# A change to a kernel

A Trainium2 kernel in raw Bass. Each change is traced through the code before it is run; then its result is given, and at the end why.

## The inputs

From the reference program:

~~~python
D_MODEL = 1024
BATCH = 1
SEQ = 256
DEPTH = 2
CHUNK = 64
EPS = 1e-6
ROPE_BASE = 10000.0
RET_HEADS = 4
RET_DIM = 128
RET_VDIM = 128
ATT_HEADS = 8
ATT_DIM = 64
ATT_LEFT_CHUNKS = 8
REL_CLIP = 128
REL_SIZE = CHUNK - 1 + REL_CLIP + 1
SB_HEADS = 16
SB_DIM = 64
SB_BLOCK = 128
N_EXPERTS = 16
N_GROUPS = 4
TOP_K = 2
D_EXPERT = 512
N_EVEN = (DEPTH + 1) // 2
N_ODD = DEPTH // 2
RET_W = RET_HEADS * RET_DIM
RET_VW = RET_HEADS * RET_VDIM
ATT_W = ATT_HEADS * ATT_DIM
EVEN_IN = 2 * RET_W + 2 * RET_VW + 3 * ATT_W
EVEN_MIX = RET_VW + ATT_W
EVEN_SPLITS = (RET_W, 2 * RET_W, 2 * RET_W + RET_VW, 2 * RET_W + 2 * RET_VW,
               2 * RET_W + 2 * RET_VW + ATT_W, 2 * RET_W + 2 * RET_VW + 2 * ATT_W)
SB_W = SB_HEADS * SB_DIM
ODD_IN = 3 * SB_W
HEAD_DIM = 64
ROPE_DIM = HEAD_DIM // 4
ROPE_THETA = 500000.0
Q_BLOCK = 128
FOX_HEADS = D_MODEL // (2 * HEAD_DIM)
NSA_HEADS = D_MODEL // (2 * HEAD_DIM)
NSA_KV_GROUPS = 2
NSA_HPG = NSA_HEADS // NSA_KV_GROUPS
def setup_inputs(seed=0):
    out = dict(first_inputs(seed))
    for name, value in second_inputs(seed + 1).items():
        if name != "x":
            out[name + "_2"] = value
    return out
def setup_inputs(seed=0):
    import zlib
    import numpy as np
    out = dict(_drawn_inputs(seed))
    spreads = {}
    factors = {'att_q_norm_g': 8.0,
     'att_k_norm_g': 3.837,
     'ev_cmp_pos_k_2': 29.431,
     'ev_cmp_pos_v_2': 4.089,
     'od_lambda_2': 8.0,
     'od_subln_g_2': 64.0,
     'att_rel_bias': 3.241}
    for name, (base, spread) in spreads.items():
        noise = np.random.default_rng([zlib.crc32(name.encode()), seed]).standard_normal(out[name].shape)
        drawn = base * np.exp(spread * noise) if base else spread * noise
        out[name] = __import__('jax').numpy.asarray(drawn.astype(out[name].dtype))
    for name, factor in factors.items():
        out[name] = (out[name] * factor).astype(out[name].dtype)
    return out
~~~

## The kernel

This version passes the check below. Parts that the changes do not touch are left out, as marked.

~~~python
import concourse.bass as bass
from concourse import mybir
from contextlib import ExitStack
import numpy as np
F32 = mybir.dt.float32
F32R = mybir.dt.float32r
I32 = mybir.dt.int32
ALU = mybir.AluOpType
ACT = mybir.ActivationFunctionType
AX = mybir.AxisListType
S, D = 256, 1024
TB = S // 128
KD = D // 128
CHUNK = 64
RET_HEADS, RET_DIM = 4, 128
ATT_HEADS = 8
HD = 64
EXPERTS, GROUPS, PER_GROUP, D_EXP = 16, 4, 4, 512
D_FF = 2816
EVEN_IN, ODD_IN, EV_IN, OD_IN = 3584, 3072, 2848, 3072
# ... lines 21 to 23 left out
RING = 3
TILE = 2048
SPLITS = 3
# ... lines 27 to 29 left out
FFN_STEPS = D_FF // FFN_STEP
PASSES = GROUPS
# ... lines 32 to 34 left out
MEM_ORDER = [("k", 0), ("v", 0), ("v", 1), ("k", 1)]
EVEN_ORDER = [0, 1, 4, 5, 2, 6, 3]
PASS_TILES = 6 * PER_GROUP
EV_ORDER = [3, 4, 5, 0, 1, 2]
class Count:
    def __init__(self, sem, at=0):
        self.sem, self.at, self.n = sem, at, 0
    def up(self):
        self.n += 1
        return self.sem, 1
    def now(self):
        return self.sem, self.at + self.n
class Plan:
    def __init__(self):
        self.tiles, self.chunks, self.turns, self.splits = [], [], {}, []
# ... lines 50 to 54 left out
    def tile(self, user="pe", split=True):
# ... lines 56 to 59 left out
            t["order"] = self.pe_tiles
# ... lines 61 to 78 left out
        self.chunks.append(dict(q=len(self.chunks), tile=tile, ready=ready, evac=evac, done=self.evac[evac]))
        return len(self.chunks) - 1
    def turn(self, name, items):
        self.turns[name] = (self.n_turns, items)
        self.n_turns += items
def make_plan():
    p = Plan()
    st = {"ada": [], "mem": []}
# ... lines 87 to 97 left out
    def ada(count):
        for _ in range(count):
            j = len(st["ada"])
            st["ada"].append(p.tiles_of(2, user="sum" if j in SUMMED else "ada"))
# ... lines 102 to 104 left out
    def mem():
        st["mem"].append(p.tile(user="mem"))
# ... lines 107 to 117 left out
    for l in range(2):
        p.turn(f"mem{l}", KD)
    p.turn("a0h1", KD)
    for j in range(7):
        group("even_in", "act")
        ada(ADA_EVEN.count(j))
    ada(ADA_A0)
    for j in range(2):
# ... lines 126 to 132 stand in the diff
        group("odd_in", "act", then=mem if j == 1 else lambda: None)
        ada(1 <= j <= ADA_ODD)
# ... lines 135 to 141 stand in the diff
            st["cmp"] = p.tiles_of(2, split=False)
        group("ev_in", "act", min(512, EV_IN - 512 * j))
    p.turn("b0sparse", 8)
    p.turn("b0forget", 8)
    proj("ev_out", D, "dve")
    mem()
# ... lines 148 to 159 left out
def build(nc, a, out):
    plan, st = make_plan()
    tiles, chunks, turns = plan.tiles, plan.chunks, plan.turns
    ctx = ExitStack()
    with ctx:
# ... lines 165 to 176 left out
        X = sb("x_state", [128, TB, D])
        NB = sb("normed", [128, TB, D])
        PR = sb("projected", [128, TB * EVEN_IN])
        QK = sb("qk_features", [128, 16, S])
        AUX = sb("aux", [128, 3072])
# ... lines 182 to 186 left out
        CS = sb("constants", [128, a["consts"].shape[1]])
        GM = sb("feature_gains", [128, 12, KD])
        MOD = sb("modulation", [128, 2, 48])
        SCL = sb("gain_times_scale", [128, 4, KD])
# ... lines 191 to 195 left out
        RW = sb("router_w", [128, KD, EXPERTS])
        RB = sb("router_b", [128, EXPERTS])
        SCR = sb("scratch", [128, 8, 384])
        ST = sb("small", [128, 320])
        VAR = sb("variance", [128, 32])
        ROOT = sb("root", [128, 32])
        RSD = sb("reciprocal_root", [128, 32])
        SS = sb("square_sums", [128, 8])
        PART = sb("partial_variance", [128, 4])
        EPS_ = sb("epsilon", [128, 1])
# ... lines 206 to 219 left out
        ident, ones = CS[:, 0:128], CS[:, 256:384]
        before = CS[:, 128:256]
        strict = CS[:, 128:512]
        upto = CS[:, 512:640]
        after = CS[:, 640:768]
# ... lines 225 to 236 left out
        bias = AUX[:, :].rearrange("p (h n) -> p h n", h=ATT_HEADS)
        HT = QK[:, 0:8, :]
# ... lines 239 to 246 left out
        PS = ctx.enter_context(nc.psum_tensor("banks", [128, 8, 512], F32))
        B = [PS[:, i, :] for i in range(8)]
# ... lines 249 to 254 left out
        high_ready, split_ready = sem("weights_high_ready"), sem("weights_split")
# ... lines 256 to 260 left out
        copied = {"act": sem("chunk_taken_by_act"), "dve": sem("chunk_taken_by_dve")}
        ada_used, ada_copied, ada_summed = sem("ada_weights_used"), sem("ada_strips_copied"), sem("ada_summed")
        mem_used, mem_taken = sem("mem_weights_used"), sem("mem_keys_values_taken")
        mod_ready = sem("mod_in_psum")
        mod_taken = sem("mod_taken")
        c_loaded = sem("c_and_a_chunk_loaded")
        turned = sem("transposed")
        turn_taken = [sem("transposed_taken_by_act"), sem("transposed_taken_by_dve")]
# ... lines 269 to 273 left out
        squares = sem("squares_summed")
        var_ready, root_ready, normed = sem("variance_ready"), sem("root_ready"), sem("normed")
        x_ready, consts_made = sem("x_ready"), sem("constants_made")
# ... lines 277 to 296 left out
        scales_ready, gains_loaded, b1_mixed = sem("scales_ready"), sem("gains_loaded"), sem("b1_mixed")
        ask_act, told_act = sem("asked_of_act"), sem("done_by_act")
        plan_ready = sem("routing_ready")
        router_ready = sem("router_products")
# ... lines 301 to 305 left out
        NAMES = ["silu", "hidden", "turned", "turned_high", "turned_split", "y_high", "y_taken", "scattered", "multiplied", "added",
                 "used"]
        moe = {n: sem("moe_" + n) for n in NAMES[:-1]}
# ... lines 309 to 323 left out
        rows_high, rows_by_vector = sem("token_rows_high"), sem("token_rows_by_vector")
        PRR, SCRR, AUXR, NBR = [rounded(name, n) for name, n in (("projected", 5632), ("scratch", 3072), ("aux", 3072),
                                                                 ("normed", TB * D))]
        YH = PRR[:, 0:4096]
        YL = [SCRR[:, 0:2048], AUXR[:, 0:2048]]
        NH = [SCRR[:, 2048:3072], AUXR[:, 2048:3072]]
        NL = [NBR[:, tb * D:(tb + 1) * D] for tb in range(TB)]
        CHOSEN = PRR[:, 4096:4352].rearrange("p (t n) -> p t n", t=TB)
        SEL = CHOSEN.bitcast(F32)
# ... lines 333 to 338 stand in the diff
        FUS = [PR[:, 1536 + 256 * i:1792 + 256 * i] for i in range(2)]
        HHL = PARTS[:, 0:4096].rearrange("p (i k n) -> p k i n", i=2, k=KD)
        FHH, FHL = PARTS[:, 4096:4608], PARTS[:, 4608:5120]
        def slot(n):
            return W[:, n % RING, :]
# ... lines 344 to 352 left out
            s = tiles[n]["split"]
            return [ap.rearrange("p (k n) -> p k n", k=k) for ap in (high(s), low(s))]
        HIGH_AHEAD, LOW_AHEAD = {"a0": (4, 5), "b0": ()}, {"a0": (4, 6), "b0": ()}
        PASS_ORDER = [("g", 0), ("u", 0), ("g", 1), ("u", 1), ("d", 0), ("g", 2), ("u", 2), ("d", 1),
# ... lines 357 to 382 left out
        class Pairs:
# ... lines 384 to 398 left out
            def item(self, i, P):
                name = self.name
                kind, p, b = name[:2], i, 0
# ... lines 402 to 476 left out
        def _(eng):
# ... lines 478 to 490 left out
            def load(n, src):
                for i in range(2):
                    free(n, i)
                    load_half(n, i, src)
# ... lines 495 to 498 left out
            def ada(count=1):
# ... lines 500 to 509 left out
                eng.wait_ge(weights_used, tiles[plan.splits[s]]["order"] + 1)
# ... lines 511 to 513 left out
            def mem():
                kind, l = MEM_ORDER[loaded_mems[0]]
                load(st["mem"][loaded_mems[0]], a[{"k": "ca_wk_2", "v": "ca_wv_2"}[kind]][l])
                loaded_mems[0] += 1
            def stream(name, w):
                for j, (ts, _) in enumerate(st[name]):
                    group(ts, w[j])
            mats = {"g": "exp_w_gate", "u": "exp_w_up", "d": "exp_w_down"}
            def expert_source(l, kind, group, e, half):
                w = a[mats[kind]][l].rearrange("(g e) i x p n -> g e i x p n", e=PER_GROUP)
                return w[group, e, half]
# ... lines 525 to 542 stand in the diff
                eng.wait_ge(plan_ready, 2 * l + 1)
                over = eng.value_load(FLAG[0:1, 0:1], min_val=0, max_val=1)
                group = eng.value_load(FLAG[0:1, 1:2], min_val=0, max_val=GROUPS - 1)
                with eng.If(over == 1):
                    eng.wait_ge(split_ready, 2 * (tiles[base + PASSES * PASS_TILES + SPLITS - 1]["split"] + 1))
                    for i, (kind, e) in enumerate(PASS_ORDER):
                        for half in range(2):
                            n = 2 * i + half
                            if n >= RING:
                                eng.wait_ge(ovf[l]["used"], n - RING + 1)
# ... lines 553 to 556 left out
            def feed_forward(l):
                base = st[f"ffn{l}"]
# ... lines 559 to 563 left out
                first_split = tiles[base]["split"]
                if tiles[base - 1]["user"] == "mem":
                    eng.wait_ge(mem_used, tiles[base - 1]["order"] + 1)
                with eng.Fori(0, (FFN_STEPS - 1) // 2) as it:
                    for j in range(6):
                        n = base + 2 + j
                        src = source(j % 3, it * 2 + 1 + j // 3)
# ... lines 571 to 627 left out
        def _(eng):
# ... lines 629 to 636 left out
                eng.wait_ge(split_ready, 2 * (tiles[n]["split"] + 1))
# ... lines 638 to 652 left out
            def stay_busy(bank, count):
                for _ in range(count):
                    eng.matmul(B[bank][:, :], FILL[:, :], FILL[:, :].unsqueeze(1).to_broadcast([128, 4, 128]),
                               start=True, stop=True, skip_group_check=True)
            def turn(name, source, busy=()):
                first, items = turns[name]
                for i in range(items):
                    x = first + i
                    if i >= 4 and busy:
                        stay_busy(4, busy[i - 4])
                    if x >= 4:
                        eng.wait_ge(turn_taken[x % 2], (x - 4) // 2 + 1)
                    for tb in range(TB):
                        mm = eng.transpose(B[x % 4][:, tb * 128:(tb + 1) * 128], source(i, tb), ident)
                    mm.then_inc(*trn.up())
            def turns_taken(name):
                first, items = turns[name]
                for e in range(2):
                    eng.wait_ge(turn_taken[e], (first + items) // 2)
# ... lines 672 to 719 left out
                              (high(tiles[t]["split"])[:, 0:4 * n], low(tiles[t]["split"])[:, 0:4 * n])]
# ... lines 721 to 730 left out
            def project(name, width=lambda j: 512, between=lambda j: None, fresh=None, halfway=lambda j: None):
                for j, (ts, qs) in enumerate(st[name]):
                    group(ts, qs, width(j), None if j else fresh, lambda: halfway(j))
                    between(j)
            def ada_part(j, i, bank):
                if j in IN_SPLITS:
                    n = IN_SPLITS.index(j)
                    if i == 0:
                        eng.wait_ge(chunk_loaded[n], 16 + 32)
                    w = (IN_HIGH, IN_LOW)[i][:, (len(st["even_in"]) * 2 - 3 + n) % SPLITS, :]
                else:
                    t = st["ada"][j][i]
                    loaded(t)
                    w = slot(t)
                w = w.rearrange("p (k n) -> p k n", k=4)
                for k in range(4):
                    mm = eng.matmul(B[bank][32 * k:32 * (k + 1), :], CF[:, 4 * i + k:4 * i + k + 1].to_broadcast([128, 32]),
                                    w[:, k, :], start=i == 0, stop=i == 1, skip_group_check=True)
                mm.then_inc(ada_used, 1)
            def ada_parts(j, bank):
                for i in range(2):
                    ada_part(j, i, bank)
            def modulate(j, bank, after=0, at=0):
                acc, bank = ACC[j % 2], B[bank]
                if j in SUMMED:
                    column = ones[:, 0:1]
                    eng.wait_ge(ada_summed, 2 * (tiles[st["ada"][j][1]]["order"] + 1))
                else:
                    column = one_in_32
                    eng.wait_ge(ada_copied, STRIPS.index(j) + 1)
                if after:
                    eng.wait_ge(mod_taken, after)
                if (j % 12) // 2 in (2, 5):
                    mm = eng.matmul(bank[:, :], column.to_broadcast([128, 128]), acc, start=True, stop=True)
                else:
                    for i in range(4):
                        mm = eng.matmul(bank[:, at + i:at + i + 1], acc[:, i * 128:(i + 1) * 128], column,
                                        start=True, stop=True)
                mm.then_inc(mod_ready, 1)
# ... lines 770 to 785 left out
            def turn_normed(name, busy=()):
                normed_n[0] += 1
                eng.wait_ge(normed, normed_n[0])
                turn(name, lambda i, tb: NB[:, tb, i * 128:(i + 1) * 128], busy)
# ... lines 790 to 978 left out
            def scatter(m, taken, sources):
                for c in range(4):
                    h, tb = c // 2, c % 2
                    backs = [BACK[:, back * S + tb * 128:back * S + (tb + 1) * 128] for back, _ in sources]
                    for i, (_, y) in enumerate(sources):
                        eng.matmul(B[4 + c][:, :], backs[i], YH[:, y * D + h * 512:y * D + (h + 1) * 512],
                                   start=i == 0, stop=False)
                    if c == 0:
                        eng.wait_ge(m["y_taken"], taken)
                    for i, (_, y) in enumerate(sources):
# ... lines 989 to 1001 stand in the diff
                eng.matmul(B[7][:, 4:8], ones, hot[:, 0, :], start=True, stop=False)
                eng.matmul(B[7][:, 4:8], before, hot[:, 1, :], start=False, stop=True)
                eng.matmul(B[7][:, 8:12], ones, hot[:, 0, :], start=True, stop=False)
                eng.matmul(B[7][:, 8:12], ones, hot[:, 1, :], start=False, stop=True).then_inc(router_ready, 1)
# ... lines 1006 to 1013 stand in the diff
                combine_weights()
                stay_busy(0, 6)
                eng.wait_ge(mod_taken, 16 + 8 * l)
                first_split = tiles[base]["split"]
                with eng.Fori(0, PASSES) as p:
                    def wait_tile(i):
                        eng.wait_ge(split_ready, p * 2 * PASS_TILES + 2 * (first_split + i + 1))
                        return high(first_split + i), low(first_split + i)
                    experts_pass(moe, p + PASSES * l, p + 5 * l, wait_tile, False)
# ... lines 1023 to 1118 left out
                            mm.then_inc(feature_turned, 2)
                    features_wait(RET_HEADS)
# ... lines 1121 to 1134 stand in the diff
            turn_normed("a1h1", (2, 2, 2, 2))
            def in_odd(j):
                if 2 <= j:
                    modulate(14 + j, 2 + j % 2, 13 + j)
# ... lines 1139 to 1142 left out
            eng.wait_ge(mod_taken, 20)
            P1 = pview(ODD_IN)
            eng.wait_ge(copied["act"], chunks[st["odd_in"][-1][1][-1]]["done"])
# ... lines 1146 to 1148 left out
            def stick_scores(t):
# ... lines 1150 to 1152 left out
                for to, keys, asks in ((slice(0, 256), slice(0, 128), slice(0, 256)),
                                       (slice(256, 384), slice(128, 256), slice(128, 256))):
                    for e in range(2):
                        rows = slice(HD * e, HD * (e + 1))
# ... lines 1157 to 1160 left out
            for t in range(STICKS + 2):
# ... lines 1162 to 1173 left out
                if t >= 2:
# ... lines 1175 to 1180 left out
                    for e in range(2):
                        h, rows = 2 * (t - 2) + e, slice(HD * e, HD * (e + 1))
                        v = [P1[:, jb, 2048 + HD * h:2048 + HD * (h + 1)] for jb in range(TB)]
                        eng.matmul(B[6][rows, 0:256], v[0], A[:, e, 0:256], start=True, stop=False)
                        mm = eng.matmul(B[6][rows, 128:256], v[1], A[:, e, 256:384], start=False, stop=True)
                    mm.then_inc(stick_valued, 1)
                if t in (2, 4, 6, 8):
                    modulate(19 + t // 2, 7, 19 + t // 2)
# ... lines 1189 to 1198 stand in the diff
            HC = ST[:, 0:60]
            def sparse_source(i, tb):
# ... lines 1201 to 1297 left out
                s0, f0 = tiles[base]["split"], FFN_STEPS * l
# ... lines 1299 to 1364 left out
        def _(eng):
# ... lines 1366 to 1375 left out
            def splits(end):
                while at_split[0] < end:
                    s = at_split[0]
                    at_split[0] += 1
                    t = tiles[plan.splits[s]]
                    for i in range(2):
                        eng.wait_ge(w_loaded[t["slot"]][i], t["loaded"])
                        if s >= SPLITS and i == 0:
                            eng.wait_ge(weights_used, tiles[plan.splits[s - SPLITS]]["order"] + 1)
                        eng.activation(half_of(high(s), i, t["size"]), half_of(slot(t["n"]), i, t["size"]), ACT.Copy)\
                           .then_inc(high_ready, 1)
# ... lines 1387 to 1391 left out
            def take_turned(name, dst, affine=None, split=False):
                first, items = turns[name]
                for i in range(items):
                    x = first + i
                    if x % 2 == 0:
                        eng.wait_ge(turned, x + 1)
                        if affine is None or affine(i) is None:
                            ins = eng.activation(dst(i), B[x % 4][:, 0:S], ACT.Copy)
                        else:
                            g, s = affine(i)
                            if s is None:
                                ins = eng.activation(dst(i), B[x % 4][:, 0:S], ACT.Copy, scale=g)
                            else:
                                ins = eng.activation(dst(i), B[x % 4][:, 0:S], ACT.Identity, scale=g, bias=s)
                        ins.then_inc(turn_taken[0], 1)
                    if split and i % 2 == 1:
                        high_features(i - 1, 2, (x + 1) // 2)
# ... lines 1409 to 1423 left out
                    last = min(end, tiles[ts[1]]["split"] + 3)
# ... lines 1425 to 1428 left out
            sq, warmed = [0], [0]
            def warm(function):
                warmed[0] += 1
                eng.activation(WARM[:, warmed[0] - 1:warmed[0]], EPS_[:, :], function)
            def square(dst, src, at):
                sq[0] += 1
                eng.activation(dst, src, ACT.Square, accum_out=SS[:, at:at + 1]).then_inc(squares, 1)
# ... lines 1436 to 1442 left out
            def norm_x(n):
                warm(ACT.Sqrt)
                for tb in range(TB):
                    if n:
                        eng.wait_ge(x_ready, 2 * n - 1 + tb)
                    elif tb == 0:
                        eng.wait_ge(x_loaded, 16)
                    square(NB[:, tb, :], X[:, tb, :], tb)
                    if n:
                        eng.wait_ge(squares, sq[0])
                        eng.activation(ROOT[:, tb:tb + 1], SS[:, tb:tb + 1], ACT.Sqrt, scale=1.0 / D, bias=EPS_[:, :])\
                           .then_inc(root_ready, 1)
# ... lines 1455 to 1460 stand in the diff
                eng.wait_ge(squares, sq[0])
                eng.activation(ROOT[:, to:to + 1], SS[:, sums:sums + 1], ACT.Sqrt, scale=1.0 / D,
                               bias=PART[:, part:part + 1]).then_inc(root_ready, 1)
            def norm_rows(places):
                seen = set()
                for i, (bank, h, tb, ready) in enumerate(places):
# ... lines 1467 to 1487 left out
            def norm_project(name, done):
                qs = [(q, j, tb) for j, (_, pair_) in enumerate(st[name]) for tb, q in enumerate(pair_)]
                warm(ACT.Sqrt)
                for j, (ts, _) in enumerate(st[name]):
                    splits(tiles[ts[1]]["split"] + 3)
                norm_rows(chunk_places(qs))
                norm_new_x(done)
            def await_ask():
                asked[0] += 1
                eng.wait_ge(ask_act, asked[0])
# ... lines 1498 to 1568 left out
            def experts_pass(m, P, G, l, y, used_at, high_at, exact):
# ... lines 1570 to 1615 left out
                eng.wait_ge(m["used"], used_at(2 * PLACE["d", 3] + 1))
                for h in range(2):
# ... lines 1618 to 1636 stand in the diff
                        for x in range(2):
                            eng.wait_ge(w_loaded[t["slot"]][x], t["loaded"] + p * (16 * PASS_TILES // RING))
                            if x == 0:
                                eng.wait_ge(weights_used, p * PASS_TILES + (t["order"] - SPLITS + 1))
                            eng.activation(half_of(high(t["split"]), x), half_of(slot(t["n"]), x), ACT.Copy)\
# ... lines 1642 to 1648 left out
            def feature(i):
                return HT[:, i, :]
            def copy_ada(j, bank):
                eng.wait_ge(ada_used, 2 * (STRIPS.index(j) + 1))
                eng.activation(ACC[j % 2], B[bank][:, :], ACT.Copy).then_inc(ada_copied, 1)
            def take_mem(m, halves):
                kind, l = MEM_ORDER[m]
# ... lines 1656 to 1679 left out
            end = tiles[st["even_in"][-1][0][1]]["split"] + 1
# ... lines 1681 to 1686 left out
                last = min(end, tiles[ts[1]]["split"] + 3)
# ... lines 1688 to 1711 left out
            def in_a0(t):
# ... lines 1713 to 1718 left out
                if t <= 3:
                    copy_ada(10 + t, 6)
                if t == 3:
                    eng.wait_ge(ada_used, 2 * (STRIPS.index(IN_SPLITS[-1]) + 1))
            copy_ada(9, 6)
            attention(Pairs("a0", P0), HIGH_AHEAD["a0"], in_a0)
# ... lines 1725 to 1737 stand in the diff
            take_project("odd_in", lambda j, tb: P1[:, tb, j * 512:(j + 1) * 512],
                         tiles[st["odd_in"][-1][0][1]]["split"] + 1)
            take_turned("a1qk", lambda i: QK[:, i, :], lambda i: (HD ** -0.5, None) if i < 8 else None)
            eng.preload_act_table_set("natural_log_exp_and_others")
            for t in range(STICKS + 3):
                if t < STICKS:
                    eng.wait_ge(stick_scored, t + 1)
                    g = stick_logs_at(t)
                    eng.activation(g, stick_banks(t), ACT.Abs).then_inc(*done.up())
                    eng.wait_ge(*done.now())
                    eng.activation(g, g, ACT.Exp, scale=-1.0).then_inc(*done.up())
                    eng.wait_ge(*done.now())
                    eng.activation(g, g, ACT.Ln, bias=1.0).then_inc(stick_log, 1)
# ... lines 1751 to 1755 left out
                if 2 <= t < STICKS + 2:
                    eng.wait_ge(stick_valued, t - 1)
                    eng.activation(HH[:, t - 2, :], B[6][:, 0:S], ACT.Copy).then_inc(stick_high, 1)
# ... lines 1759 to 1767 stand in the diff
            P2 = pview(EV_IN)
            first_split = tiles[st["ev_in"][0][0][0]]["split"]
            for j, (ts, qs) in enumerate(st["ev_in"]):
                lo = 512 * EV_ORDER[j]
                splits(first_split + (4, 6, 8, 10, 11, 12)[j])
                if j == 4:
                    eng.wait_ge(gates_summed, 1)
                    eng.activation(CT, B[2][:, 0:S], ACT.Copy).then_inc(gates_copied, 1)
                if j == 5:
                    eng.wait_ge(cmp_dve, 4)
                    eng.activation(ST[:, 60:120], ST[:, 60:120], ACT.Tanh, scale=0.7978845608028654).then_inc(cmp_act, 1)
# ... lines 1779 to 1797 left out
            for e in range(2):
                rows = slice(HD * e, HD * (e + 1))
# ... lines 1800 to 1810 left out
                s = tiles[st[f"caq{l}"][0]]["split"]
# ... lines 1812 to 1820 left out
            def feed_forward(l):
# ... lines 1822 to 1824 left out
                splits(tiles[st[f"caq{l}"][0]]["split"] + 5)
                base, f0 = tiles[st[f"ffn{l}"]], FFN_STEPS * l
# ... lines 1827 to 1859 left out
                end = tiles[st[f"ffn{l}"] + 3 * FFN_STEPS - 1]["order"] + 1
# ... lines 1861 to 1885 left out
        def _(eng):
            vec = Count(vec_done)
            V = eng.tensor_tensor
            told, roots, sqn = [0], [0], [0]
            def settle():
                eng.wait_ge(*vec.now())
# ... lines 1892 to 1894 left out
            def wide(ap, *shape):
                return ap.to_broadcast(list(shape))
# ... lines 1897 to 1900 left out
            def splits(end):
                while at_split[0] < end:
                    s = at_split[0]
                    at_split[0] += 1
                    n = plan.splits[s]
                    for i in range(2):
                        eng.wait_ge(high_ready, 2 * s + i + 1)
                        low_half(s, n, i, tiles[n]["size"])
# ... lines 1909 to 1912 left out
            def take_turned(name, dst, affine=None, split=False):
# ... lines 1914 to 1937 left out
            def normalise(src):
# ... lines 1939 to 1942 left out
                ins.then_inc(normed, 1)
            def norm_x():
                sqn[0] += TB
                for tb in range(TB):
                    roots[0] += 1
                    eng.wait_ge(root_ready, roots[0])
                    eng.reciprocal(RSD[:, tb:tb + 1], ROOT[:, tb:tb + 1]).then_inc(*vec.up())
# ... lines 1950 to 1963 stand in the diff
                        tmp = PR[:, (q % 4) * 512:(q % 4 + 1) * 512]
                        V(tmp, B[4 + q % 4][:, :], GB[:, gate, j * 512:(j + 1) * 512], ALU.mult).then_inc(copied["dve"], 1)
# ... lines 1966 to 1971 stand in the diff
            taken = copied["dve"]
            def low_parts(count, gain=None, first=0):
# ... lines 1974 to 1990 left out
            def add_normed(gain, places, done, new=True):
                seen = set()
                for i, (bank, h, tb) in enumerate(places):
# ... lines 1994 to 1997 left out
                    to = slice(h * 512, (h + 1) * 512)
                    V(NB[:, tb, to], B[bank][:, :], GB[:, gain, to], ALU.mult).then_inc(taken, 1)
                    if tb in seen:
# ... lines 2001 to 2005 left out
                        for x in range(2):
                            to = slice(x * 512, (x + 1) * 512)
# ... lines 2008 to 2026 left out
                splits(tiles[st[name][1][0][1]]["split"] + 3)
# ... lines 2028 to 2119 left out
            def copy_ada(j, bank):
                eng.wait_ge(ada_used, 2 * (STRIPS.index(j) + 1))
                eng.tensor_copy(ACC[j % 2], B[bank][:, :]).then_inc(ada_copied, 1)
# ... lines 2123 to 2128 left out
                    acc, t = ACC[j % 2], tiles[st["ada"][j][k // 4]]
# ... lines 2130 to 2144 left out
            def ada_take(j, bank, at=0):
                l, i = j // 12, j % 12
                if i == 4:
                    eng.wait_ge(gates_loaded, 16 * (l + 1))
                eng.wait_ge(mod_ready, j + 1)
                bank, to = B[bank], MOD[:, l, 4 * i:4 * i + 4]
                ada_taken[0] += 1
                if i // 2 in (2, 5):
                    g = GB[:, int(i // 2 == 5), (i % 2) * 512:(i % 2 + 1) * 512]
                    V(g, bank[:, :], g, ALU.add).then_inc(mod_taken, 1)
                else:
                    V(to, bank[:, at:at + 4], ABF[:, l, 4 * i:4 * i + 4], ALU.add).then_inc(mod_taken, 1)
                if i in (3, 9):
                    n = 2 * l + i // 6
                    eng.wait_ge(mod_taken, ada_taken[0])
                    at = 8 + 24 * (i // 6)
                    eng.scalar_tensor_tensor(out=SCL[:, n, :], in0=MOD[:, l, at:at + 8], scalar=1.0, in1=GM[:, n, :],
                                             op0=ALU.add, op1=ALU.mult).then_inc(scales_ready, 1)
            def route(l):
# ... lines 2164 to 2193 left out
                V(hot, mark, wide(gid.unsqueeze(2), 128, TB, GROUPS), ALU.is_equal).then_inc(groups_chosen, 1)
                base, rest = ST[:, 232:234], ST[:, 234:236]
                eng.tensor_scalar(base, gid, 8.0, float(SLOTS), ALU.add, ALU.mult).then_inc(*vec.up())
                settle()
                eng.tensor_scalar(rest, base, -1.0, float(SLOTS * (GROUPS - 1)), ALU.mult, ALU.add).then_inc(*vec.up())
                G = [SCR[:, tb, 0:64].rearrange("p (g j i) -> p g j i", g=4, j=4) for tb in range(TB)]
                E = [SCR[:, 2 + tb, 0:64].rearrange("p (g j i) -> p g j i", g=4, j=4) for tb in range(TB)]
                other = [wide(v4(sel)[:, tb].unsqueeze(2), 128, 4, 4, 4) for tb in range(TB)]
# ... lines 2202 to 2209 stand in the diff
                eng.tensor_reduce(pos, rk, AX.X, ALU.add).then_inc(*vec.up())
                settle()
                late, slot_in = ST[:, 230:232], ST[:, 236:238]
                eng.scalar_tensor_tensor(out=late, in0=pos, scalar=float(SLOTS), in1=rest, op0=ALU.is_ge, op1=ALU.mult)\
                   .then_inc(*vec.up())
                V(slot_in, pos, base, ALU.add).then_inc(*vec.up())
# ... lines 2216 to 2325 left out
            def add_scattered(m, l, n0):
                for c in range(4):
# ... lines 2328 to 2332 left out
                    eng.wait_ge(m["multiplied"], n)
                    xs = X[:, tb, h * 512:(h + 1) * 512]
# ... lines 2335 to 2352 stand in the diff
                        t = tiles[first["n"] + i]
                        for x in range(2):
                            eng.wait_ge(high_ready, p * 2 * PASS_TILES + (2 * t["split"] + x + 1))
                            low_half(t["split"], t["n"], x)
                    experts_pass(moe, p + PASSES * l, p + 5 * l, p,
                                 lambda i: p * PASS_TILES + (first["order"] + i + 1), low_at, False)
# ... lines 2359 to 2365 left out
            def feature(i):
# ... lines 2367 to 2389 left out
            def in_even(j):
# ... lines 2391 to 2404 left out
                if j == 3:
                    eng.wait_ge(a0_squared, 4)
                    for x in range(2):
                        for tb in range(TB):
                            to = 16 * tb + 8 * x
# ... lines 2410 to 2428 left out
            def in_a0(t):
# ... lines 2430 to 2439 left out
                if t == 1:
                    for i in range(2):
                        parts[0] += 2
                        eng.wait_ge(features_high, parts[0])
                        hl, hh = [ap[:, 2 * i:2 * i + 2, :].rearrange("p k n -> p (k n)") for ap in (HL, HH)]
                        V(hl, B[2 + i][:, :], hh.bitcast(F32), ALU.subtract).then_inc(features_split, 2)
# ... lines 2446 to 2455 stand in the diff
            def in_odd(j):
                if j >= 2:
                    ada_take(14 + j, 2 + j % 2)
            eng.tensor_scalar(minus_upto, before, 1.0, None, ALU.subtract).then_inc(*vec.up())
            eng.tensor_scalar(minus_ones, ones, -1.0, None, ALU.mult).then_inc(*vec.up())
            eng.tensor_copy(stick_ident, ident).then_inc(*vec.up())
            eng.tensor_scalar(stick_mask, strict, 1.0, 2.0 ** 100, ALU.subtract, ALU.mult).then_inc(*vec.up())
# ... lines 2463 to 2467 left out
            for t in range(STICKS + 3):
# ... lines 2469 to 2474 left out
                if 2 <= t < STICKS + 2:
                    eng.wait_ge(stick_high, t - 1)
                    V(HL[:, t - 2, :], B[6][:, 0:S], HH[:, t - 2, :].bitcast(F32), ALU.subtract).then_inc(stick_split, 1)
                if t < STICKS:
                    ada_steps(2)
                if t in (2, 4, 6, 8):
# ... lines 2481 to 2489 stand in the diff
            P2 = pview(EV_IN)
            ANG, N_, CSB = SCR[:, 0, 0:32], SCR[:, 0, 32:64], SCR[:, 4, 0:32]
# ... lines 2492 to 2646 left out
                s = tiles[st[f"caq{l}"][0]]["split"]
# ... lines 2648 to 2654 left out
                splits(tiles[st[f"caq{l}"][0]]["split"] + 5)
# ... lines 2656 to 2823 left out
    lead, (rows, columns) = w.shape[:-2], w.shape[-2:]
    blocks, steps = columns // width, rows // (256 * tiles)
    w = w.reshape(lead + (tiles, 2, steps, 128, blocks, width))
    at = len(lead)
    order = tuple(range(at)) + tuple(at + i for i in (4, 0, 1, 3, 2, 5))
# ... lines 2829 to 2851 left out
    rows = [g("norm1_g")[0], g("norm2_g")[0], g("norm1_g")[1], g("norm2_g")[1]]
# ... lines 2853 to 2863 left out
    at = np.clip(np.arange(S)[:, None] - np.arange(S)[None, :], -(CHUNK - 1), 128) + CHUNK - 1
# ... lines 2865 to 2881 left out
~~~

## The check

Each version is built for the chip and then run in the instruction-level simulator with its race detector on. The run must end, and the outputs must be finite and agree with the reference within bounds. A version can fail by a data race, a semaphore race, a deadlock, NaN or inf, wrong values, a read of memory that it has not written, or a refusal by the build. The simulator fills memory that was never written with NaN and refuses most reads of bytes that still belong to an earlier tile.

## Change 1, to the kernel above

~~~diff
--- before.py
+++ after.py
@@ -126,7 +126,7 @@
         ada(j)
         group("even_out", "dve")
     ada(ADA_OUT - 1)
-    p.turn("a0h2", KD)
+    p.turn("a0raw", 4)
     experts(0)
     p.turn("a1h1", KD)
     for j in range(6):
@@ -135,7 +135,7 @@
     p.turn("a1qk", 16)
     ada(ADA_A1)
     proj("odd_out", D, "dve")
-    p.turn("a1h2", KD)
+    p.turn("a1raw", 4)
     experts(1)
     for j in EV_ORDER:
         if j == EV_ORDER[-1]:
@@ -333,6 +333,8 @@
         SLOT_ROWS = PR[:, 5640:6664]
         BACK = PRR[:, 4352:5632]
         WSL = PR[:, 5632:5636]
+        RWG = PR[:, 6664:6792].rearrange("p (k n) -> p k n", k=KD)
+        ROUTER_SHIFT = PR[:, 6792:6808]
         FSG = [PR[:, 256 * i:256 * (i + 1)] for i in range(2)]
         FHE = PR[:, 512:1024]
         FGS = [PR[:, 1024 + 256 * i:1280 + 256 * i] for i in range(2)]
@@ -525,18 +527,17 @@
             def experts(l):
                 base = st[f"moe{l}"]
                 first_split = tiles[base]["split"]
-                for n in range(base - RING, base):
-                    if "split" in tiles[n]:
-                        eng.wait_ge(split_ready, 2 * tiles[n]["split"] + 2)
-                    else:
-                        eng.wait_ge({"ada": ada_used, "mem": mem_used}[tiles[n]["user"]], tiles[n]["order"] + 1)
-                with eng.Fori(0, PASSES) as g:
+                for i, (kind, e) in enumerate(PASS_ORDER):
+                    for half in range(2):
+                        load(base + 2 * i + half, expert_source(l, kind, 0, e, half))
+                with eng.Fori(0, PASSES - 1) as g:
                     for i, (kind, e) in enumerate(PASS_ORDER):
                         for half in range(2):
                             n = base + 2 * i + half
-                            src = expert_source(l, kind, g, e, half)
+                            src = expert_source(l, kind, g + 1, e, half)
+                            done = 2 * (first_split + 2 * i + half - RING + PASS_TILES)
                             for x in range(2):
-                                eng.wait_ge(split_ready, 2 * (first_split + 2 * i + half - RING) + x + 1 + g * 2 * PASS_TILES)
+                                eng.wait_ge(split_ready, done + x + 1 + g * 2 * PASS_TILES)
                                 load_half(n, x, src)
             def overflow(l):
                 base = st[f"moe{l}"]
@@ -989,13 +990,36 @@
                         mm = eng.matmul(B[4 + c][:, :], backs[i], YL[h][:, y * 512:(y + 1) * 512],
                                         start=False, stop=i == len(sources) - 1)
                     mm.then_inc(m["scattered"], 1)
+            def shift_products(l):
+                for k in range(KD):
+                    mm = eng.matmul(B[2][:, 0:EXPERTS], MOD[:, l, 24 + k:25 + k].to_broadcast([128, 128]), RW[:, k, :],
+                                    start=k == 0, stop=k == KD - 1)
+            def turn_raw(tb, first, rows):
+                eng.wait_ge(x_ready, rows)
+                for h in range(2):
+                    for k in range(4):
+                        at = (4 * h + k) * 128
+                        mm = eng.transpose(B[first + h][:, k * 128:(k + 1) * 128], X[:, tb, at:at + 128], ident)
+                    mm.then_inc(*trn.up())
             def route(l):
-                for tb in range(TB):
+                eng.wait_ge(scales_ready, 3 * l + 3)
+                normed_n[0] += TB
+                turn_raw(0, 2, 4 * l + 1)
+                if l == 0:
+                    ada_part(15, 0, 6)
+                    eng.wait_ge(mod_taken, 15)
+                turn_raw(1, 0, 4 * l + 2)
+                seen = turns[f"a{l}raw"][0] // 2
+                for tb, taken in enumerate(turn_taken):
                     for k in range(KD):
-                        mm = eng.matmul(B[6][:, tb * 16:(tb + 1) * 16], HT[:, k, tb * 128:(tb + 1) * 128], RW[:, k, :],
+                        if k % 4 == 0:
+                            eng.wait_ge(taken, seen + k // 4 + 1)
+                        mm = eng.matmul(B[4][:, tb * 16:(tb + 1) * 16], HT[:, k, tb * 128:(tb + 1) * 128], RWG[:, k, :],
                                         start=(k == 0), stop=(k == KD - 1))
-                mm.then_inc(router_ready, 1)
-                stay_busy(0, 5)
+                    mm.then_inc(router_ready, 1)
+                if l == 0:
+                    ada_part(15, 1, 6)
+                stay_busy(0, 0 if l == 0 else 5)
                 hot = ST[:, 256:264].rearrange("p (t g) -> p t g", t=TB)
                 eng.wait_ge(groups_chosen, l + 1)
                 eng.matmul(B[7][:, 0:4], before, hot[:, 0, :], start=True, stop=True)
@@ -1006,8 +1030,10 @@
             def experts(l):
                 route(l)
                 base = st[f"moe{l}"]
-                stay_busy(0, 8)
-                eng.wait_ge(rows_by_vector, 5 * l + 1)
+                if l == 0:
+                    modulate(15, 7, at=260)
+                stay_busy(0, 2 if l == 0 else 4)
+                eng.wait_ge(rows_by_vector, 6 * l + 2)
                 gather(5 * l)
                 turn_rows(5 * l)
                 eng.wait_ge(plan_ready, 2 * l + 2)
@@ -1121,14 +1147,13 @@
             attention(Pairs("a0", P0), in_a0)
             eng.wait_ge(mod_taken, 13)
             eng.wait_ge(out_split, PAIR_OUTS["a0"])
-            eo = [q for _, qs in st["even_out"] for q in qs]
-            project("even_out", halfway=lambda j: modulate(14, 1, at=4) if j else ada_parts(14, 0))
-            eng.wait_ge(copied["dve"], chunks[eo[1]]["done"])
-            ada_parts(15, 6)
-            eng.wait_ge(mod_taken, 15)
-            turn_normed("a0h2")
-            turns_taken("a0h2")
-            modulate(15, 7, at=260)
+            def within_out(j):
+                if j == 0:
+                    ada_parts(14, 0)
+                    shift_products(0)
+                else:
+                    modulate(14, 1, at=4)
+            project("even_out", halfway=within_out)
             experts(0)
             eng.wait_ge(moe["multiplied"], 2)
             mem_steps(16, [half_of(B[5], i, 512) for i in range(2)])
@@ -1189,10 +1214,7 @@
             stay_busy(0, 11)
             eng.wait_ge(mod_taken, 24)
             eng.wait_ge(stick_split, STICKS)
-            project("odd_out")
-            stay_busy(0, 13)
-            turn_normed("a1h2")
-            turns_taken("a1h2")
+            project("odd_out", halfway=lambda j: None if j else shift_products(1))
             experts(1)
             P2 = pview(EV_IN)
             LF = ST[:, 0:256].rearrange("p (t n) -> p t n", t=TB)
@@ -1455,6 +1477,19 @@
                 if not n:
                     eng.wait_ge(squares, sq[0])
                     take_root(SS, TB, D)
+            def norm_and_take_raw(l):
+                warm(ACT.Sqrt)
+                for tb in range(TB):
+                    eng.wait_ge(x_ready, 4 * l + 1 + tb)
+                    square(NB[:, tb, :], X[:, tb, :], tb)
+                    eng.wait_ge(squares, sq[0])
+                    eng.activation(ROOT[:, tb:tb + 1], SS[:, tb:tb + 1], ACT.Sqrt, scale=1.0 / D, bias=EPS_[:, :])\
+                       .then_inc(root_ready, 1)
+                    if tb == 0:
+                        for h in range(2):
+                            eng.wait_ge(turned, turns[f"a{l}raw"][0] + h + 1)
+                            eng.activation(HT[:, 4 * h:4 * h + 4, 0:128], B[2 + h].rearrange("p (k n) -> p k n", k=4), ACT.Copy)\
+                               .then_inc(turn_taken[0], 1)
             def root_of(sums, part, to):
                 roots[0] += 1
                 eng.wait_ge(var_ready, roots[0])
@@ -1618,19 +1653,24 @@
                     ins = eng.activation(YH[:, bass.ds(y * D + h * 512, 512)], B[h][:, :], ACT.Copy)
                 ins.then_inc(m["y_high"], 1)
             def experts(l):
+                first = tiles[st[f"moe{l}"]]
                 for tb in range(TB):
-                    ins = eng.activation(NH[tb], NB[:, tb, :], ACT.Copy)
-                ins.then_inc(rows_high, 1)
-                first = tiles[st[f"moe{l}"]]
-                splits(first["split"] + SPLITS)
-                eng.wait_ge(router_ready, 2 * l + 1)
-                eng.activation(ST[:, 0:32], B[6][:, 0:32], ACT.Sigmoid).then_inc(*told.up())
+                    eng.wait_ge(normed, 3 * l + tb + 3)
+                    eng.activation(NH[tb], NB[:, tb, :], ACT.Copy).then_inc(rows_high, 1)
+                    if tb == 0:
+                        warm(ACT.Sigmoid)
+                await_ask()
+                eng.activation(ST[:, 0:32], ST[:, 0:32], ACT.Sigmoid).then_inc(*told.up())
+                if l == 0:
+                    copy_ada(15, 6)
+                splits(first["split"] + 2)
                 take_rows(5 * l)
                 take_gathered(5 * l, l, 0)
                 eng.wait_ge(xg_taken, 36 * l + 4)
                 high_gathered(0)
-                eng.wait_ge(rows_by_vector, 5 * l + 5)
+                eng.wait_ge(rows_by_vector, 6 * l + 6)
                 high_gathered(1)
+                splits(first["split"] + SPLITS)
                 with eng.Fori(0, PASSES) as p:
                     def high_at(i):
                         t = tiles[first["n"] + i]
@@ -1725,13 +1765,11 @@
             splits(tiles[st["even_out"][-1][0][1]]["split"])
             copy_ada(14, 0)
             take_project("even_out", None, tiles[st["even_out"][-1][0][1]]["split"] + 1)
-            norm_x(1)
-            copy_ada(15, 6)
-            eng.wait_ge(scales_ready, 2)
-            take_turned("a0h2", feature, lambda i: (SCL[:, 1, i:i + 1], MOD[:, 0, 24 + i:25 + i]))
+            splits(tiles[st["moe0"]]["split"] + 1)
+            norm_and_take_raw(0)
             experts(0)
             norm_x(2)
-            eng.wait_ge(scales_ready, 3)
+            eng.wait_ge(scales_ready, 4)
             take_turned("a1h1", feature, lambda i: (SCL[:, 2, i:i + 1], MOD[:, 1, i:i + 1]), True)
             take_mem(0, B[5].rearrange("p (a n) -> p a n", a=2))
             P1 = pview(ODD_IN)
@@ -1759,9 +1797,7 @@
                 if t >= STICKS:
                     splits(at_split[0] + 1)
             take_project("odd_out", None)
-            norm_x(3)
-            eng.wait_ge(scales_ready, 4)
-            take_turned("a1h2", feature, lambda i: (SCL[:, 3, i:i + 1], MOD[:, 1, 24 + i:25 + i]))
+            norm_and_take_raw(1)
             experts(1)
             norm_whole_x(8)
             take_features(KD, lambda k: GM[:, 4, k:k + 1])
@@ -1950,14 +1986,42 @@
                     settle()
                     ins = eng.tensor_scalar(NB[:, tb, :], X[:, tb, :], RSD[:, tb:tb + 1], None, ALU.mult)
                 ins.then_inc(normed, 1)
+            def norm_and_take_raw(l):
+                sqn[0] += TB
+                for tb in range(TB):
+                    roots[0] += 1
+                    eng.wait_ge(root_ready, roots[0])
+                    eng.reciprocal(RSD[:, tb:tb + 1], ROOT[:, tb:tb + 1]).then_inc(*vec.up())
+                    settle()
+                    eng.tensor_scalar(NB[:, tb, :], X[:, tb, :], RSD[:, tb:tb + 1], None, ALU.mult).then_inc(normed, 1)
+                    if tb == 0:
+                        for h in range(2):
+                            eng.wait_ge(turned, turns[f"a{l}raw"][0] + h + 3)
+                            eng.tensor_copy(HT[:, 4 * h:4 * h + 4, 128:256], B[h].rearrange("p (k n) -> p k n", k=4))\
+                               .then_inc(turn_taken[1], 1)
+            def fold_gains(l):
+                eng.wait_ge(scales_ready, 3 * l + 2)
+                V(RWG, RW[:, :, :], wide(SCL[:, 2 * l + 1, :].unsqueeze(2), 128, KD, EXPERTS), ALU.mult).then_inc(*vec.up())
+                eng.tensor_copy(ROUTER_SHIFT, B[2][:, 0:EXPERTS]).then_inc(scales_ready, 1)
+            def take_logits(l):
+                for tb in range(TB):
+                    eng.wait_ge(router_ready, 3 * l + tb + 1)
+                    to = slice(tb * EXPERTS, (tb + 1) * EXPERTS)
+                    ins = eng.scalar_tensor_tensor(out=ST[:, to], in0=B[4][:, to], scalar=RSD[:, tb:tb + 1],
+                                                   in1=ROUTER_SHIFT, op0=ALU.mult, op1=ALU.add)
+                ins.then_inc(ask_act, 1)
+            def low_rows(l, tb):
+                eng.wait_ge(rows_high, 2 * l + tb + 1)
+                V(NL[tb], NB[:, tb, :], NH[tb].bitcast(F32), ALU.subtract).then_inc(rows_by_vector, 1)
             def project(name, end=len(plan.splits), between=lambda j: None, before=lambda j: None):
                 for j, (ts, _) in enumerate(st[name]):
                     before(j)
                     splits(min(end, tiles[ts[1]]["split"] + 3))
                     between(j)
-            def add_projected(name, gate, end=len(plan.splits)):
+            def add_projected(name, gate, end=len(plan.splits), ahead=lambda j: None, behind=lambda j: None):
                 for j, (ts, qs) in enumerate(st[name]):
                     splits(min(end, tiles[ts[1]]["split"] + 3))
+                    ahead(j)
                     for tb, q in enumerate(qs):
                         c = chunks[q]
                         eng.wait_ge(by_name[c["ready"][0]], c["ready"][1])
@@ -1966,6 +2030,7 @@
                         eng.wait_ge(copied["dve"], c["done"])
                         xs = X[:, tb, j * 512:(j + 1) * 512]
                         V(xs, xs, tmp, ALU.add).then_inc(*((x_ready, 1) if j == 1 else vec.up()))
+                    behind(j)
             def finish_x():
                 for tb in range(TB):
                     eng.memset(FINI[:, tb:tb + 1], 0.0).then_inc(x_ready, 1)
@@ -2202,8 +2267,9 @@
                 own = [wide(v4(sel)[:, tb].unsqueeze(3), 128, 4, 4, 4) for tb in range(TB)]
                 for tb in range(TB):
                     V(E[tb], other[tb], own[tb], ALU.is_equal).then_inc(*vec.up())
+                low_rows(l, 1)
                 eng.wait_ge(groups_chosen, l + 1)
-                eng.wait_ge(router_ready, 2 * l + 2)
+                eng.wait_ge(router_ready, 3 * l + 3)
                 rk, pos = ST[:, 204:212].rearrange("p (t g) -> p t g", t=TB), ST[:, 212:214]
                 V(rk, B[7][:, 0:8].rearrange("p (t g) -> p t g", t=TB), hot, ALU.mult).then_inc(*vec.up())
                 settle()
@@ -2335,18 +2401,16 @@
                     V(xs, xs, TMP[c % 2], ALU.add).then_inc(m["added"], 1)
                 eng.wait_ge(m["added"], n0 + 4)
             def experts(l):
-                eng.wait_ge(rows_high, l + 1)
-                for tb in range(TB):
-                    ins = V(NL[tb], NB[:, tb, :], NH[tb].bitcast(F32), ALU.subtract)
-                ins.then_inc(rows_by_vector, 1)
                 first = tiles[st[f"moe{l}"]]
-                splits(first["split"] + SPLITS)
+                low_rows(l, 0)
+                take_logits(l)
+                route(l)
                 if l == 0:
                     ada_take(15, 7, 260)
-                route(l)
                 take_gathered(5 * l, l, 1)
                 low_gathered(5 * l)
                 copy_back(5 * l, 0)
+                splits(first["split"] + SPLITS)
                 eng.wait_ge(backs_copied, 5 * l + 1)
                 with eng.Fori(0, PASSES) as p:
                     def low_at(i):
@@ -2446,10 +2510,13 @@
                 if t <= 5:
                     ada_take(8 + t, 7 if t <= 4 else 1)
             attention(Pairs("a0", P0), LOW_AHEAD["a0"], in_a0)
-            add_projected("even_out", 0, tiles[st["even_out"][-1][0][1]]["split"] + 1)
-            ada_take(14, 1, 4)
-            norm_x()
-            take_turned("a0h2", feature, lambda i: (SCL[:, 1, i:i + 1], MOD[:, 0, 24 + i:25 + i]))
+            def in_even_out(j):
+                if j:
+                    ada_take(14, 1, 4)
+                    splits(tiles[st["moe0"]]["split"] + 1)
+            add_projected("even_out", 0, tiles[st["even_out"][-1][0][1]]["split"] + 1, in_even_out,
+                          lambda j: None if j else fold_gains(0))
+            norm_and_take_raw(0)
             experts(0)
             norm_x()
             take_turned("a1h1", feature, lambda i: (SCL[:, 2, i:i + 1], MOD[:, 1, i:i + 1]), True)
@@ -2481,9 +2548,8 @@
                     ada_take(19 + t // 2, 7)
                 if t >= STICKS:
                     splits(at_split[0] + 1)
-            add_projected("odd_out", 0)
-            norm_x()
-            take_turned("a1h2", feature, lambda i: (SCL[:, 3, i:i + 1], MOD[:, 1, 24 + i:25 + i]))
+            add_projected("odd_out", 0, behind=lambda j: None if j else fold_gains(1))
+            norm_and_take_raw(1)
             experts(1)
             norm_whole_x()
             low_parts(KD, lambda k: GM[:, 4, k:k + 1])
~~~

### Trace

1. Hunks, in order:
 - Plan: turns "a0h2"/"a1h2" (8 items) become "a0raw"/"a1raw" (4).
 - New names RWG = PR 6664:6792 and ROUTER_SHIFT = PR 6792:6808.
 - Sync: the first expert pass is loaded by `load`, then a loop of three trips.
 - PE: `shift_products` (B[2]), `turn_raw` (B[2],B[3], then B[0],B[1]), logits in B[4], ada 15 split across the route, `modulate(15, 7, at=260)` moved after it, `rows_by_vector` 6l+2.
 - ACT: `norm_and_take_raw`, NH copies per tb, in-place sigmoid on ST, later splits, a1h1 wait of 4.
 - DVE: matching halves, `fold_gains`, `take_logits`, `low_rows`, `ahead`/`behind`.

2. Loads. PASS_TILES is 24 and RING is 3, so a tile keeps its slot from pass to pass. At g=0, index 0, x=0 the wait is 2*(first+21)+1, which is the first half of the tile three back. At g=1 it adds 48. At g=2, index 23, it is 2*(first+44)+x+1+96, again three back, in pass 3. Sources run over groups 0, then 1 to 3. ACT expects `t["loaded"] + p * 128`, that is 8 tiles of 16 per slot. The first pass relies on `free`, which is left out.

3. `scales_ready`. Increments are j=3 →1, j=9 →2, fold(0) →3, j=15 →4, j=21 →5, fold(1) →6. The folds wait for 2 and 5, PE for 3 and 6, and ACT at a1h1 for 4. All values match, and `ada_take(15)` comes after fold(0).

4. Turn counts. PE raises `turned` four times per layer. ACT waits first+1 and first+2 and raises its taken count by 2. DVE waits first+3 and first+4 and does likewise. The old rule, half the items to each engine, holds. For a1h1, bank x%4 may have been read by the other engine; `eng.wait_ge(taken, seen + k // 4 + 1)` for both engines in the route already covers all four banks.

5. Does `turn_raw` overwrite live banks? B[2] was read by `ROUTER_SHIFT, B[2][:, 0:EXPERTS]`, closed by scales_ready 3l+3. B[1] holds modulate 14, closed by `mod_taken, 15`. B[0] holds strip 14, copied before modulate 14 could run. Bank 3's last users in attention are left out, though PE has waited for `out_split` or `stick_split`.

6. Removed wait `copied["dve"], chunks[eo[1]]["done"]` before bank 6. `turn_raw(0)` first waits x_ready 4l+1, raised by the j=1, tb=0 add, after both j=0 chunks were copied. `turn_raw(1)` waits for the fourth chunk too, so B[4] is free for logits.

7. Can the new order deadlock at l=0? DVE takes 14 in `ahead(1)`; PE modulates 14 at the halfway of j=1. That needs ACT's `copy_ada(14, 0)`, which precedes the last even_out split. Next DVE splits moe tile 0. Its load needs A15a (after A14b used), A15b (after an even_out split), then the last even_out tile split, done by `splits(min(end, ...))` before `ahead`. ACT splits that moe tile before its norm. No cycle. `copy_ada(15, 6)` comes after the ask; PE reaches `ada_part(15, 1, 6)` without needing ACT's sigmoid. The third expert split waits on both engines only past the gather.

8. Operands and first writes. RWG ends at column 6792 and the shift at 6808, inside 7168. They overlie P0, but fold(0) follows even_out chunk 0, after PE's attention. At l=1, P1 occupies 6144 columns. `shift_products` has no increment; the chunk-0 wait in `add_projected` covers it, since halfway lies before that chunk's end. MOD 24:32 is complete: mod_taken 13 at l=0, 24 at l=1. RW for layer 1 is now read during odd_out; its load wait is left out.

9. Values. The logit is RSD·Σ x·SCL·W + Σ shift·W. The gain index 2l+1 and shift columns 24+k match the removed affine. `take_logits` has one PSUM tensor input, B[4]; the other is SBUF. RSD is settled. HT receives columns 0:128 from ACT and 128:256 from DVE, four features per bank, as PE's `k % 4` waits assume.

10. Rows. ACT waits `normed` 3l+tb+3, so two increments must precede layer 0's pair: a0h1 and presumably one from `normalise`, whose callers are not printed; later layers add three. `rows_high` becomes 2 per layer and DVE waits 2l+tb+1. `rows_by_vector` gains one: the waits become 6l+2 and 6l+6. The in-place NL write follows NH of the same tb, and PE no longer transposes NB. `router_ready` is 3 per layer, with waits 3l+1, +2 and +3.

11. Same-bank accesses. PE increments `router_ready` after tb=0 and then writes B[4] 16:32, while DVE's tb=0 read of B[4] 0:16 waits only for 3l+1. Likewise `modulate(15, 7, at=260)` follows PE's last B[7] product with only `ada_copied` as a wait, while DVE reads `B[7][:, 0:8]` after the same product. The bytes are disjoint, but the Trainium skill's PSUM page says disjoint columns of one bank and quadrant still collide between TensorE and VectorE. Nothing printed orders the B[7] pair. For B[4], DVE runs a 1024-wide `low_rows` first, so overlap in time is unlikely.

12. Is that sharing new? The earlier code writes `modulate(14, 1, at=4)` after waiting only for mod_taken 13, while take 13 reads B[1] 0:4 and would be the 14th. The visible waits do not order those, although `out_split` may. This suggests, without proving, that disjoint columns are accepted by the check.

13. ACT's `warm` calls grow by two in total; WARM's width is left out.

14. Weighing. Counters, loads, turns and formulas agree. The riskiest access is PE's write to B[7] 260:264 beside DVE's read of 0:8. No wait closes it; only the disjoint columns separate them. If the detector works by bank, this is a data race, with B[4] as a second. A pass is the more likely forecast, with B the main alternative.

Verdict before the run: it passes the check (chance of passing: 62 in 100).

### Result

The version failed with a data race.

~~~text
PsumBankConflict: PSUM bank conflict (core 0): DVE READ(banks) and the earlier PE WRITE(banks) both use PSUM bank 4, partitions 0-31, and nothing orders them: the earlier instruction is PE instruction #776 and engine DVE is only synchronized with PE instructions through #768.
Prior Instruction I-2640 :  PE Matmult out=[dt.float32@banks_set+2064:[[4096, 128], [1, 16]]] in=[dt.float32@projected_set+6776:[[7168, 128], [1, 16]], dt.float32@qk_features_set+1920:[[4096, 128], [1, 128]]] start_tensor_calc=False stop_tensor_calc=True tile_size=(128, 128) tile_position=(0, 0)  update:S[router_products]++1
Current Instruction I-10733 : DVE TensorScalarPtr wait:S[router_products]>=1 out=[dt.float32@small_set:[[320, 128], [1, 16]]] in=[dt.float32@banks_set+2048:[[4096, 128], [1, 16]], dt.float32@reciprocal_root_set:[[32, 128], [1, 1]], dt.float32@projected_set+6792:[[7168, 128], [1, 16]]] op0=AluOpType.mult reverse0=False op1=AluOpType.add reverse1=False apply_transpose=False is_tensor_scalar_addr=False is_scalar_tensor_tensor=True is_tensor_tensor_scan=False negate_second_output=False 
~~~

## Trying a fix

Step 11 found it: PE #776 writes B[4] 16:32 (offset 2064) for the second token block, while DVE's first `take_logits` reads 0:16 (offset 2048) after `router_products` 1, covering PE through #768. Its B[7] pair has the same slip.

~~~diff
--- before.py
+++ after.py
@@ -1015,9 +1015,10 @@
                         if k % 4 == 0:
                             eng.wait_ge(taken, seen + k // 4 + 1)
-                        mm = eng.matmul(B[4][:, tb * 16:(tb + 1) * 16], HT[:, k, tb * 128:(tb + 1) * 128], RWG[:, k, :],
+                        mm = eng.matmul(B[4 + tb][:, tb * 16:(tb + 1) * 16], HT[:, k, tb * 128:(tb + 1) * 128], RWG[:, k, :],
                                         start=(k == 0), stop=(k == KD - 1))
                     mm.then_inc(router_ready, 1)
                 if l == 0:
                     ada_part(15, 1, 6)
+                    modulate(15, 7, at=260)
                 stay_busy(0, 0 if l == 0 else 5)
                 hot = ST[:, 256:264].rearrange("p (t g) -> p t g", t=TB)
@@ -1031,6 +1032,4 @@
                 route(l)
                 base = st[f"moe{l}"]
-                if l == 0:
-                    modulate(15, 7, at=260)
                 stay_busy(0, 2 if l == 0 else 4)
                 eng.wait_ge(rows_by_vector, 6 * l + 2)
@@ -2008,5 +2007,5 @@
                     eng.wait_ge(router_ready, 3 * l + tb + 1)
                     to = slice(tb * EXPERTS, (tb + 1) * EXPERTS)
-                    ins = eng.scalar_tensor_tensor(out=ST[:, to], in0=B[4][:, to], scalar=RSD[:, tb:tb + 1],
+                    ins = eng.scalar_tensor_tensor(out=ST[:, to], in0=B[4 + tb][:, to], scalar=RSD[:, tb:tb + 1],
                                                    in1=ROUTER_SHIFT, op0=ALU.mult, op1=ALU.add)
                 ins.then_inc(ask_act, 1)
@@ -2405,7 +2404,7 @@
                 low_rows(l, 0)
                 take_logits(l)
-                route(l)
                 if l == 0:
                     ada_take(15, 7, 260)
+                route(l)
                 take_gathered(5 * l, l, 1)
                 low_gathered(5 * l)
~~~

B[4] and B[5] each hold one block's logits; both are free after `turn_raw(1)` has waited for the last output chunk. Modulation 15 is written and taken in B[7] before `groups_chosen` releases the routing products. ACT's `copy_ada(15, 6)` needs only the logits and `ada_part(15, 1, 6)`, so the earlier waits form no cycle. No count changes. The remaining risk is a later fault, in the gather or in left-out lines, that the first one hid. Chance of passing: 77 in 100.

The patched version passed the check.

The run confirms that the race on bank 4 is gone; the patched version was not run on a chip. Separate banks cure that fault. The B[7] hunks, tested only together with it, give up the change's later place for modulation 15, so PE and DVE now deal with it before the routing products. "needs only the logits" is false: ACT's copy also follows NH copies that wait for `normed`. DVE raises `normed` before it takes the logits, so this adds no cycle.

## Why change 1 failed

The rule is that the detector judges a PE write and a DVE read by bank and partitions and asks that something order them, even when their columns are disjoint. The kernel before the change also put both blocks' logits in one bank, but incremented `router_ready` once, after both tb loops.

A chip would be harmed whenever the accesses overlap in time: the Trainium skill's PSUM page measures TensorE-write against VectorE-read collisions on one bank and quadrant even at disjoint columns, with an error and wrong data. The run does not show how often they would overlap here.

The trace in hindsight. Step 11 found the exact pair and the rule, then discounted it: "DVE runs a 1024-wide `low_rows` first, so overlap in time is unlikely". A likely duration is not an order. `low_rows` waits on ACT's `rows_high`, and nothing in it waits for PE's tb=1 products.

Step 12 then inferred from `modulate(14, 1, at=4)` that disjoint columns are accepted. It had itself noted that `out_split` may order that pair, so the precedent showed nothing. Step 14 repeated this as "only the disjoint columns separate them", ranked bank 7 above bank 4 and forecast a pass.

By the same rule no printed wait ordered PE's write to `B[7]` 260:264 against DVE's `B[7][:, 0:8]` read. No run names that pair, and the patched version no longer has it. In the kernel before the change, `modulate(15, 7, at=260)` and DVE's take of it both stood before the `B[7]` products, which wait for the `groups_chosen` that DVE raises after its take. The counts in steps 2, 3 and 10 hold.

To carry over. When a change turns one completion increment over a PSUM bank into one per part, check that no engine reads the first part while PE still writes the next part in that bank and quadrant. Neither disjoint columns nor a long instruction in between orders them.
